# A change to a kernel

A Trainium2 kernel in Tile. Each change is traced through the code before it is run; then its result is given, and at the end why.

## The inputs

From the reference program:

~~~python
D_MODEL = 1024
BATCH = 1
SEQ = 256
DEPTH = 1
MEM_LEN = 256
CHUNK = 64
ML_HEADS = 4
ML_DV = D_MODEL // ML_HEADS
ML_DQK = ML_DV // 2
ML_QK_W = ML_HEADS * ML_DQK
ML_V_W = ML_HEADS * ML_DV
GDN_DK = 128
GDN_DV = 128
GDN_QK_HEADS = D_MODEL // GDN_DK
GDN_V_HEADS = 2 * GDN_QK_HEADS
GDN_QK_W = GDN_QK_HEADS * GDN_DK
GDN_V_W = GDN_V_HEADS * GDN_DV
GDN_CONV_CH = 2 * GDN_QK_W + GDN_V_W
CONV_K = 4
XA_HEADS = 4
XA_DH = D_MODEL // XA_HEADS
N_EXPERTS = 32
TOP_K = 4
D_EXPERT = D_MODEL
SWIGLU_LIMIT = 7.0
SWIGLU_ALPHA = 1.702
MOE_BLOCK = 256
DN_ALPHA = (2 * DEPTH) ** 0.25
DN_BETA = (8 * DEPTH) ** -0.25
LN_EPS = 1e-5
RMS_EPS = 1e-6
IN_SPLITS = (ML_QK_W, ML_QK_W, ML_V_W, ML_V_W, 2 * ML_HEADS,
             GDN_CONV_CH, GDN_V_W, GDN_V_HEADS, GDN_V_HEADS, D_MODEL, D_MODEL)
IN_W = sum(IN_SPLITS)
kernel_name = 'hybrid_mlstm_gdn_xattn_moe_deepnorm'
~~~

The reference program's inputs, by name, type and shape:

~~~text
x: float32 [1, 256, 1024]
mem: float32 [1, 256, 1024]
ln_in_g: float32 [1024]
ln_in_b: float32 [1024]
w_in: float32 [1, 1024, 11304]
ml_gate_bias: float32 [1, 8]
ml_norm_g: float32 [1, 1024]
gdn_conv_w: float32 [1, 4, 4096]
gdn_a_log: float32 [1, 16]
gdn_dt_bias: float32 [1, 16]
gdn_norm_g: float32 [1, 128]
w_branch_ml: float32 [1, 1024, 1024]
w_branch_gdn: float32 [1, 2048, 1024]
w_mix_out: float32 [1, 1024, 1024]
ln1_g: float32 [1, 1024]
ln1_b: float32 [1, 1024]
xa_wq: float32 [1, 1024, 1024]
xa_wk: float32 [1, 1024, 1024]
xa_wv: float32 [1, 1024, 1024]
xa_wo: float32 [1, 1024, 1024]
ln2_g: float32 [1, 1024]
ln2_b: float32 [1, 1024]
w_router: float32 [1, 1024, 32]
b_router: float32 [1, 32]
w_gu: float32 [1, 32, 1024, 2048]
b_gu: float32 [1, 32, 2048]
w_dn: float32 [1, 32, 1024, 1024]
b_dn: float32 [1, 32, 1024]
ln3_g: float32 [1, 1024]
ln3_b: float32 [1, 1024]
~~~

## The kernel

This version passes the check below. Parts that the changes do not touch are left out, as marked.

~~~python
from contextlib import ExitStack
import concourse.bass as bass
import concourse.tile as tile
from concourse import mybir
from concourse._compat import with_exitstack
F32 = mybir.dt.float32
F32R = mybir.dt.float32r
BF16 = mybir.dt.bfloat16
I32 = mybir.dt.int32
U32 = mybir.dt.uint32
AF = mybir.ActivationFunctionType
OP = mybir.AluOpType
AX = mybir.AxisListType
PSUM = bass.MemoryType.PSUM
DRAM = bass.MemoryType.DRAM
S = 256
D = 1024
KT = 8
CH = 64
NCH = S // CH
HQ = 8
HV = 16
MH = 4
NE = 32
CAP = 64
ALPHA = 2.0 ** 0.25
NEG = -1.0e30
RING = 21
ORD = "qqqkqkkkvvvvvvvvmmmmmmmm"
JY = 2
FILL = ["", "", "g", "", "u", ""]
IY = 4
R1 = 7
GB = 2
GR = 0
GK = 1
KD = (1, 0, 1, 0, 1, 1, 0, 1)
KS = 10
DS = 6
LN1Y = 2
GM_PRE = 3
R0 = 2
LY = 3
LY0 = 2
LY1 = 1
RY = [1, 0, 1, 1, 1, 2]
LK = 2
MQ0, MK0, MV0, MO0, MIF0 = 0, 512, 1024, 2048, 3072
CV0, GZ0, GA0, GM0, GG0 = 3080, 7176, 9224, 9256, 10280
class Block:
    def __init__(self, w2d, r0, c0, x, tm=False, first=True, last=True, evac=None, before=None, after=None):
        self.w2d, self.r0, self.c0, self.x, self.tm = w2d, r0, c0, x, tm
        self.first, self.last, self.evac, self.before, self.after = first, last, evac, before, after
        self.ps, self.half_evac = None, None
@with_exitstack
def tile_layer(ctx: ExitStack, tc: tile.TileContext, A, out, stop=None):
# ... lines 57 to 61 left out
    const = ctx.enter_context(tc.tile_pool(name="const", bufs=1))
    keep = ctx.enter_context(tc.tile_pool(name="keep", bufs=1))
    dram = ctx.enter_context(tc.tile_pool(name="dram", bufs=1, space=DRAM))
    pctx = ctx.enter_context(ExitStack())
    psum = pctx.enter_context(tc.tile_pool(name="psum", bufs=1, space=PSUM))
    sm = ctx.enter_context(tc.tile_pool(name="small", bufs=2))
    rctx = ctx.enter_context(ExitStack())
    wpool = rctx.enter_context(tc.tile_pool(name="wpool", bufs=1, side="right"))
    act1 = rctx.enter_context(tc.tile_pool(name="act1", bufs=6, side="right"))
    tctx = ctx.enter_context(ExitStack())
    TMP = [tctx.enter_context(tc.tile_pool(name="tmp", bufs=9, side="right"))]
    lctx = ctx.enter_context(ExitStack())
    act2 = lctx.enter_context(tc.tile_pool(name="act2", bufs=9))
    mk_pool = lctx.enter_context(tc.tile_pool(name="mix_small", bufs=1))
    def ps_proj(name):
        return psum.tile([128, 512], F32, name=name, tag="pp", bufs=3)
    def ps_misc(name):
        return psum.tile([128, 512], F32, name=name, tag="pt", bufs=5)
    def a1(shape, dt, name):
        return act1.tile(shape, dt, name=name, tag="a1")
    def a2(shape, dt, name):
        return act2.tile(shape, dt, name=name, tag="a2")
    def t2(shape, name, dt=F32):
        return TMP[-1].tile(shape, dt, name=name, tag="t2")
    def bcast_row(dst, ap1d):
        nc.gpsimd.dma_start(dst, bass.AP(tensor=ap1d.tensor, offset=ap1d.offset, ap=[[0, 128], [1, D]]))
    def dump(t):
        nc.sync.dma_start(out[0].rearrange("(t p) d -> p t d", p=128), t)
    blocks = []
    sides = []
    def load(b, by_cols=False):
        b.raw = wpool.tile([128, KT, 256], F32, name="w_raw", tag="w_raw", bufs=2)
        b.hi, b.lo = [], []
        for c in range(2 if by_cols else 0):
            cs = slice(c * 128, (c + 1) * 128)
            nc.sync.dma_start(b.raw[:, :, cs],
                              b.w2d[b.r0:b.r0 + D, b.c0 + c * 128:b.c0 + (c + 1) * 128].rearrange("(k p) c -> p k c", p=128))
        for kh in range(0 if by_cols else 2):
            r0 = b.r0 + kh * 512
            nc.sync.dma_start(b.raw[:, 4 * kh:4 * kh + 4],
                              b.w2d[r0:r0 + 512, b.c0:b.c0 + 256].rearrange("(k p) c -> p k c", p=128))
    def split_part(b, c):
        if b.tm:
            shape, raw = [128, 4, 256], b.raw[:, 4 * c:4 * c + 4]
        else:
            shape, raw = [128, KT, 128], b.raw[:, :, c * 128:(c + 1) * 128]
        sp = wpool.tile([128, 2] + shape[1:], F32R, name="w_sp", tag="w_sp", bufs=4)
        hi, lo = sp[:, 0], sp[:, 1]
        nc.scalar.copy(hi, raw)
        nc.vector.tensor_sub(lo, raw, hi)
        b.hi.append(hi)
        b.lo.append(lo)
    def half(b, c, ks=None):
        xh, xl = b.x
        if b.ps is None:
# ... lines 117 to 134 left out
    def step_sides():
        for g in list(sides):
            try:
                next(g)
            except StopIteration:
                sides.remove(g)
    def drain(g):
        if g in sides:
            for _ in g:
                pass
            sides.remove(g)
    def spawn(g):
        sides.append(g)
        try:
            next(g)
        except StopIteration:
            sides.remove(g)
        return g
    def run_blocks(seq, ahead=()):
        full = list(seq) + list(ahead)
        def get(i):
            return full[i] if i < len(full) else None
# ... lines 157 to 183 left out
    def evac_now(gen):
        for _ in gen:
            pass
    ident = const.tile([128, 128], F32, name="ident")
    imj = mk_pool.tile([128, 128], F32, name="imj")
    nc.gpsimd.iota(imj, pattern=[[1, 128]], base=0, channel_multiplier=-1, allow_small_or_imprecise_dtypes=True)
    nc.vector.tensor_scalar(ident, imj, 0.0, None, op0=OP.is_equal)
    ones = const.tile([128, 128], F32, name="ones")
    nc.vector.memset(ones, 1.0)
    eps_ln = const.tile([128, 1], F32, name="eps_ln")
    nc.vector.memset(eps_ln, 1e-5)
    tri = const.tile([128, 128], BF16, name="tri")
    nc.gpsimd.tensor_scalar(tri, imj, 0.0, None, op0=OP.is_gt)
    ones_b = const.tile([128, 128], BF16, name="ones_b")
    nc.gpsimd.memset(ones_b, 1.0)
    eps_rms = const.tile([128, 1], F32, name="eps_rms")
# ... lines 200 to 204 left out
    hres = keep.tile([128, 2, D], F32, name="hres")
    def affine_col(dst, src, g, b, on_act):
        if on_act:
            nc.scalar.activation(dst, src, AF.Identity, bias=b, scale=g)
        else:
            nc.vector.tensor_scalar(dst, src, g, b, op0=OP.mult, op1=OP.add)
# ... lines 211 to 226 left out
    def gen_affine(gb, g, b, n):
        bcast_row(gb[:, 0], g)
        bcast_row(gb[:, 1], b)
        for _ in range(n):
            yield
        for t in range(2):
            yield
            nc.vector.tensor_mul(hres[:, t], hres[:, t], gb[:, 0])
            yield
            nc.vector.tensor_add(hres[:, t], hres[:, t], gb[:, 1])
    def small_params():
        P = {}
        P["gb_r"] = t2([16, 128], "gb_r")
        for i, nm in enumerate(("ln_in_g", "ln_in_b")):
            nc.gpsimd.dma_start(P["gb_r"][8 * i:8 * i + 8], A[nm].rearrange("(k p) -> k p", p=128))
        rb = P["rb"] = mk_pool.tile([128, 2], F32, name="rb")
        nc.gpsimd.memset(rb, 0.0)
        def col(dst, ap, off, n, step):
            nc.gpsimd.dma_start(dst, bass.AP(tensor=ap.tensor, offset=ap.offset + off, ap=[[step, n], [1, 1]]))
        col(rb[0:4, 0:1], A["ml_gate_bias"], 0, 4, 1)
# ... lines 247 to 250 left out
        P["smif"] = mk_pool.tile([128, KT, 8], F32, name="smif")
        P["sgab"] = mk_pool.tile([128, KT, 32], F32, name="sgab")
# ... lines 253 to 260 left out
    P = small_params()
# ... lines 262 to 265 left out
    mask128 = mk_pool.tile([128, 128], F32, name="mask128")
    nc.vector.tensor_scalar(mask128, imj, 0.0, NEG, op0=OP.is_lt, op1=OP.mult)
    mask_t = mk_pool.tile([128, CH], F32, name="mask_t")
    mask_n = mk_pool.tile([128, CH], F32, name="mask_n")
# ... lines 270 to 273 left out
    sel_m = mk_pool.tile([MH, MH, 128], F32, name="sel_m")
    nc.vector.tensor_copy(sel_m, ident[:MH, :MH][:, :, None].to_broadcast([MH, MH, 128]))
    sel_p = a2([16, HQ, 2, 64], F32, "sel_p")
    r16 = mk_pool.tile([16, 2, HQ], F32, name="r16")
    nc.vector.tensor_copy(r16, ident[:16, :16].rearrange("r (p h) -> r p h", p=2))
    nc.vector.tensor_copy(sel_p, r16.rearrange("r p h -> r h p")[:, :, :, None].to_broadcast([16, HQ, 2, 64]))
    rst = mk_pool.tile([96, 2, 3, HQ], F32, name="rst")
# ... lines 281 to 283 left out
    sgn = mk_pool.tile([128, 1], F32, name="sgn")
# ... lines 285 to 297 left out
    kT_d = dram.tile([128, KT * S], F32, name="kT_d")
    memT_d = dram.tile([2, 128, KT * S], F32R, name="memT_d")
    C = {}
    def gen_ln_in():
        st = sm.tile([128, 2, 2, 6], F32, name="ln_st0")
        mv = sm.tile([128, 2, 4], F32, name="ln_mv0")
        for _ in range(LY0):
# ... lines 305 to 311 left out
        for _ in range(LY1):
# ... lines 313 to 315 left out
        pg = ps_misc("ps_gbin")
        nc.tensor.transpose(pg[:, :16], P["gb_r"], ident[:16, :16])
        gbc = mk_pool.tile([128, 16], F32, name="gbc_in")
        nc.vector.tensor_copy(gbc, pg[:, :16])
        for _ in range(LY):
            yield
        for i, _ in enumerate(transpose_split(hres, hT_hi, hT_lo, gbc)):
            if i % LK == LK - 1:
                yield
    def ev_xk(u):
        def f(ps):
            nc.scalar.copy(kT_sp[:, 2 * u:2 * u + 2], ps)
            if u == 3:
                for i, m in enumerate((memT_hi, memT_lo)):
                    nc.gpsimd.dma_start(memT_d[i], m.rearrange("p k t -> p (k t)"))
                nc.gpsimd.dma_start(kT_d, kT_sp.rearrange("p k t -> p (k t)"))
            return
            yield
        return f
    def gen_rows0():
        fac = C["fac"] = mk_pool.tile([128, 1], F32, name="fac")
# ... lines 337 to 343 left out
        cw = C["cw"] = mk_pool.tile([128, 4, 32], F32, name="cw")
        nc.vector.tensor_copy(cw, pv[:, 0:128].rearrange("p (j t) -> p j t", j=4))
        ng = C["ng"] = mk_pool.tile([128, 9], F32, name="ng")
# ... lines 347 to 349 left out
    def gen_rows():
# ... lines 351 to 356 left out
        stack = C["stack"] = mk_pool.tile([96, S], F32, name="stack")
        nc.vector.memset(stack, 0.0)
        L = slice(64, 112)
        R = a2([128, 8, S], F32, "row_tmp")
# ... lines 361 to 371 left out
        for _ in range(RY[0]):
# ... lines 373 to 376 left out
        for _ in range(RY[1]):
# ... lines 378 to 384 left out
        for _ in range(RY[2]):
# ... lines 386 to 390 left out
        for _ in range(RY[3]):
            yield
        gam = stack[0:16]
        pg = ps_misc("ps_gcol")[:, :NCH * 24].rearrange("p (c q h) -> p c q h", c=NCH, q=3)
# ... lines 395 to 398 left out
        gcol = C["gcol"] = mk_pool.tile([128, NCH, 3, HQ], F32, name="gcol")
        nc.vector.tensor_copy(gcol, pg)
        edec = C["edec"] = mk_pool.tile([128, NCH, HQ], F32, name="edec")
        nc.vector.tensor_sub(edec, gcol[:, :, 2], gcol[:, :, 0])
        nc.scalar.activation(edec, edec, AF.Exp)
        egam = C["egam"] = mk_pool.tile([128, NCH, HQ], F32, name="egam")
        nc.scalar.activation(egam, gcol[:, :, 0], AF.Exp)
        for _ in range(RY[4]):
# ... lines 407 to 410 left out
        mc = C["mc"] = mk_pool.tile([MH, S], F32, name="mc")
# ... lines 412 to 414 left out
        for _ in range(RY[5]):
# ... lines 416 to 425 left out
        egt = C["egt"] = mk_pool.tile([128, NCH, HV], F32, name="egt")
        nc.scalar.activation(egt, pe1, AF.Exp)
        mflo = C["mflo"] = mk_pool.tile([128, 2, MH], F32, name="mflo")
        nc.scalar.activation(mflo, pc[:, :, 1], AF.Exp, scale=-1.0)
        mcol = C["mcol"] = mk_pool.tile([128, 2, MH], F32, name="mcol")
# ... lines 431 to 455 left out
    ss = mk_pool.tile([128, NCH, 16], F32, name="ss")
    one_col = mk_pool.tile([128, 63], F32, name="one_col")
    nc.gpsimd.memset(one_col, 0.0)
    nc.gpsimd.memset(one_col[:, 31:32], 1.0)
    ss_sel = mk_pool.tile([64, 8, 2], F32, name="ss_sel")
# ... lines 461 to 464 left out
    b2 = mk_pool.tile([128, NCH, HQ], F32, name="b2")
    begam = mk_pool.tile([128, NCH, HQ], F32, name="begam")
    rbeta = mk_pool.tile([128, NCH, HQ], F32, name="rbeta")
    def conv_taps(ps, ch0):
        cw = C["cw"]
        y = t2([128, 2, S], "cv_y")
        for c in range(2):
            nc.scalar.activation(y[:, c], ps[:, c], AF.Copy, scale=cw[:, 3, ch0 + c:ch0 + c + 1])
        for j in range(1, 4):
            for c in range(2):
                nc.vector.scalar_tensor_tensor(y[:, c, j:], ps[:, c, :S - j], cw[:, 3 - j, ch0 + c:ch0 + c + 1],
                                               y[:, c, j:], op0=OP.mult, op1=OP.add)
        return y
# ... lines 478 to 525 left out
    def gen_kk():
        e_t, e_n, gcol = C["e_t"], C["e_n"], C["gcol"]
        yield
        t = sm.tile([128, NCH, HQ], F32, name="b2_t")
# ... lines 530 to 547 left out
    def gen_inv():
        a_n = C["e_n"]
        an2 = a_n.rearrange("p h c j -> p (h c) j")
        a_d = dram.tile([4, 32, 32, 32], F32, name="a_d")
# ... lines 552 to 561 left out
        for _ in range(4):
# ... lines 563 to 574 left out
        xt_d = dram.tile([4, 32, 32, 32], F32, name="xt_d")
        x_d = dram.tile([2, 32, 32, 32], F32, name="x_d")
# ... lines 577 to 587 left out
        for _ in range(IY):
# ... lines 589 to 627 left out
    oss = mk_pool.tile([128, NCH, HQ], F32, name="oss")
    def gen_scan():
# ... lines 630 to 633 left out
        for c in range(NCH):
            V = {}
            def key_state(g):
                gs = slice(4 * g, 4 * g + 4)
                p = ps_misc("ps_ks").rearrange("p (h d) -> p h d", h=4)
                for k in range(4):
                    for par in range(2):
                        nc.tensor.matmul(p[par * 64:par * 64 + 64, k], kq[g][:, k, c, 0], st[:, 4 * g + k, par],
                                         start=True, stop=True)
                t1 = t2([128, 4, 128], "sc_t")
                nc.vector.tensor_mul(t1, p, begam[:, c, gs][:, :, None].to_broadcast([128, 4, 128]))
                nc.vector.tensor_sub(vP[g][:, :, c], vP[g][:, :, c], t1)
# ... lines 646 to 705 left out
        t = sm.tile([128, NCH, HQ], F32, name="os_t")
# ... lines 707 to 721 left out
    M = {}
    def ev_mqk(u):
        def f(ps):
            if "qk" not in M:
                M["qk"] = a1([128, 2, MH, S], F32, "mqk")
            nc.scalar.activation(M["qk"][:, u // 2, 2 * (u % 2):2 * (u % 2) + 2], ps, AF.Copy,
                                 scale=1.0 if u < 2 else 128.0 ** -0.5)
            return
            yield
        return f
    def ev_mv(u):
        def f(ps):
            if "v" not in M:
                M["v"] = a1([128, 2, MH, 256], F32, "mvt")
            nc.scalar.copy(M["v"][:, :, u], ps)
            return
            yield
        return f
    def gen_mlstm():
        mqk, mvt, mc, mcol, mflo = M["qk"], M["v"], C["mc"], C["mcol"], C["mflo"]
        hm = M["h"] = a1([128, 2, D], F32, "hm")
        v4 = mk_pool.tile([128, 3, MH, 2], F32, name="ml_v")
        E = {}
# ... lines 745 to 791 left out
    def ev_gm(u):
        def f(ps):
            if "gm" not in M:
                M["gm"] = a1([128, KT, S], F32, "gm")
            nc.scalar.activation(M["gm"][:, 2 * u:2 * u + 2], ps, AF.Sigmoid)
            return
            yield
        return f
# ... lines 800 to 821 left out
    def ev_yml(u):
        def f(ps):
            m = M["gm"][:, 2 * u:2 * u + 2]
            nc.vector.tensor_mul(m, m, ps)
            return
            yield
        return f
    og = []
    def ev_gz(u):
        def f(ps):
            drain(C["scan"])
            if len(og) <= u // 4:
                og.append((a2([128, KT, S], F32R, f"og_hi{u // 4}"), a2([128, KT, S], F32R, f"og_lo{u // 4}")))
            sg = t2([128, 2, S], "gate_s")
            nc.scalar.activation(sg, ps, AF.Silu)
            hi, lo = og[u // 4]
            ks = slice(2 * (u % 4), 2 * (u % 4) + 2)
            nc.vector.tensor_mul(sg, sg, C["oT"][u // 4][:, ks])
            yield
            nc.scalar.copy(hi[:, ks], sg)
            nc.vector.tensor_sub(lo[:, ks], sg, hi[:, ks])
        return f
    mT = []
    def ev_gg(u):
        def f(ps):
            if "gg" not in M:
                M["gg"] = a1([128, 4, 2, S], F32, "gg")
            nc.scalar.activation(M["gg"][:, u], ps, AF.Sigmoid)
            return
            yield
        return f
    def ev_yg(u):
        def f(ps):
            if not mT:
                mT.extend([a1([128, KT, S], F32R, "mT_hi"), a1([128, KT, S], F32R, "mT_lo")])
            sg = M["gg"][:, u]
            ks = slice(2 * u, 2 * u + 2)
            for c in range(2):
                nc.vector.tensor_mul(sg[:, c], sg[:, c], ps[c])
            nc.vector.tensor_add(sg, sg, M["gm"][:, ks])
            nc.scalar.copy(mT[0][:, ks], sg)
            nc.vector.tensor_sub(mT[1][:, ks], sg, mT[0][:, ks])
            return
            yield
        return f
    LN = {}
    def ev_res(which, u):
        def f(ps, t=slice(0, 2)):
            if which not in LN:
                LN[which] = (sm.tile([128, 2, 4, 6], F32, name=f"ln_st{which}"), sm.tile([128, 2, 4], F32, name=f"ln_mv{which}"))
            cs = slice(u * 256, (u + 1) * 256)
            nc.vector.scalar_tensor_tensor(hres[:, t, cs], hres[:, t, cs], ALPHA, ps, op0=OP.mult, op1=OP.add)
            for i in (range(2) if isinstance(t, slice) else [t]):
                nc.vector.bn_stats(LN[which][0][:, i, u], hres[:, i, cs])
            return
            yield
        return f
    def ev_norm(which):
        def f(ps, t):
            for _ in ev_res(which, 3)(ps, t):
                pass
            st, mv = LN[which]
            nc.vector.bn_aggr(mv[:, t, 0:2], st[:, t])
            nc.scalar.activation(mv[:, t, 2:3], mv[:, t, 1:2], AF.Sqrt, bias=eps_ln)
            nc.vector.reciprocal(mv[:, t, 3:4], mv[:, t, 2:3])
            nc.vector.tensor_scalar(hres[:, t], hres[:, t], mv[:, t, 0:1], mv[:, t, 3:4], op0=OP.subtract, op1=OP.mult)
        return f
# ... lines 889 to 914 left out
    for i, _ in enumerate(transpose_split(mt, memT_hi, memT_lo)):
# ... lines 916 to 922 left out
    def start_kk():
        def g():
            yield from gen_kk()
            yield from gen_inv()
            while C.get("v_done", 0) < HQ:
                yield
            yield from gen_scan()
        C["scan"] = spawn(g())
    conv[KS].before = start_kk
    def start_decay():
        spawn(gen_decay())
# ... lines 934 to 959 left out
    XA = {}
    def load_mem2():
        for i in range(2):
            XA["m"] = XA.get("m", ()) + (a1([128, KT, S], F32R, f"memT2_{i}"),)
            nc.gpsimd.dma_start(XA["m"][i].rearrange("p k t -> p (k t)"), memT_d[i])
# ... lines 965 to 975 left out
    TMP.append(rctx.enter_context(tc.tile_pool(name="tmp2", bufs=7, side="right", reuse_waits="tile")))
    late = ctx.enter_context(tc.tile_pool(name="late", bufs=1, reuse_waits="tile"))
    ring1 = ctx.enter_context(tc.tile_pool(name="ring1", bufs=R1, reuse_waits="tile"))
    xctx = ctx.enter_context(ExitStack())
    xa2 = xctx.enter_context(tc.tile_pool(name="xa2", bufs=3, reuse_waits="tile"))
    def ax(shape, dt, name):
        return xa2.tile(shape, dt, name=name, tag="ax")
    W = {"n": 0, "pool2": None, "t": {}}
    LOADS = [(0, i) for i in range(8)]
    for e in range(1, NE + 1):
        LOADS += [(e, i) for i in range(8) if e < NE] + [(e - 1, i) for i in range(8, 12)]
    def load_expert_tile():
        n = W["n"]
        if n >= NE * 12:
            return
        W["n"] += 1
        e, i = LOADS[n]
        r = n if n < RING - 1 else (list(range(8)) + [RING - 1] + list(range(8, RING - 1)))[(n - RING + 1) % RING]
        if r < R1:
            w = ring1.tile([128, 2 * D], F32, name="ew1", tag="ew1")
        elif r < R1 + 6:
            w = a1([128, 2 * D], F32, "ew2")
        elif r < R1 + 8:
            w = wpool.tile([128, 2 * D], F32, name="ew3", tag="w_raw", bufs=2)
        elif r < R1 + 12:
            w = wpool.tile([128, 2 * D], F32, name="ew4", tag="w_sp", bufs=4)
        else:
            w = W["pool2"].tile([128, 2 * D], F32, name="ew5", tag="ew5")
        if i < 8:
            nc.sync.dma_start(w, A["w_gu"][0, e, i * 128:(i + 1) * 128, :])
        else:
            k = i - 8
            for q in range(2) if n == NE * 12 - 1 else [slice(0, 2)]:
                nc.sync.dma_start(w.rearrange("p (k c) -> p k c", k=2)[:, q],
                                  A["w_dn"][0, e, k * 256:(k + 1) * 256, :].rearrange("(p k) c -> p k c", k=2)[:, q])
        W["t"][e, i] = w
    gbr = late.tile([32, 128], F32, name="gbr")
    for i, nm in enumerate(("ln1_g", "ln1_b", "ln2_g", "ln2_b")):
        nc.gpsimd.dma_start(gbr[8 * i:8 * i + 8], A[nm].rearrange("o (k p) -> (o k) p", p=128))
    gbc = late.tile([128, 32], F32, name="gbc")
    wr = late.tile([128, KT, NE], F32, name="wr")
    nc.gpsimd.dma_start(wr, A["w_router"][0].rearrange("(k p) e -> p k e", p=128))
    br = late.tile([1, NE], F32, name="br")
    nc.gpsimd.dma_start(br, A["b_router"])
    bgu = late.tile([128, 512], F32, name="bgu")
    for g in range(4):
        nc.gpsimd.dma_start(bgu[g * 32:(g + 1) * 32], A["b_gu"][0, :, g * 512:(g + 1) * 512])
    bdn = late.tile([128, 512], F32, name="bdn")
# ... lines 1024 to 1026 left out
    io32 = late.tile([128, NE], F32, name="io32")
    nc.gpsimd.iota(io32, pattern=[[1, NE]], base=0, channel_multiplier=0, allow_small_or_imprecise_dtypes=True)
    io64 = late.tile([128, CAP], F32, name="io64")
    nc.gpsimd.iota(io64, pattern=[[1, CAP]], base=1, channel_multiplier=0, allow_small_or_imprecise_dtypes=True)
    def affine2(dst, src, k, on_act):
        affine_col(dst, src, gbc[:, 16 + k:17 + k], gbc[:, 24 + k:25 + k], on_act)
    def gen_ln1():
        pg2 = ps_misc("ps_g2")
        nc.tensor.transpose(pg2[:, :32], gbr, ident[:32, :32])
        nc.vector.tensor_copy(gbc, pg2[:, :32])
        hi = XA["h_hi"] = a1([128, KT, S], F32R, "h1T_hi")
        lo = XA["h_lo"] = a1([128, KT, S], F32R, "h1T_lo")
        for _ in range(LN1Y):
            yield
        yield from transpose_split(hres, hi, lo, gbc)
        kT = XA["kT"] = a1([128, KT, S], F32, "kT")
        nc.gpsimd.dma_start(kT.rearrange("p k t -> p (k t)"), kT_d)
        yield from gen_affine(ax([128, 2, D], F32, "ln1_gb"), A["ln1_g"], A["ln1_b"], 6)
    RT = {}
    def gen_router():
        pb = ps_misc("ps_rb")
        nc.tensor.matmul(pb[:NE, 0:1], br, ones[0:1, 0:1], start=True, stop=False)
        for k in range(KT):
            nc.tensor.matmul(pb[:NE, 0:1], wr[:, k], gbc[:, 24 + k:25 + k], start=False, stop=k == KT - 1)
        rb = RT["b"] = late.tile([NE, 1], F32, name="rbias")
        nc.vector.tensor_copy(rb, pb[:NE, 0:1])
# ... lines 1053 to 1060 left out
    def ev_xv(u):
        def f(ps):
            if "v" not in XA:
                XA["v"] = a1([128, 2, D], F32, "xv")
            nc.scalar.copy(XA["v"][:, :, u * 256:(u + 1) * 256], ps)
            return
            yield
        return f
    def attention(hd, q):
# ... lines 1070 to 1074 left out
        v4 = sm.tile([128, 2, 4], F32, name="x_v")
# ... lines 1076 to 1090 left out
        pT = t2([128, 2, S], "x_pT")
        nc.scalar.copy(pT, ppt)
        yield
        po = ps_misc("ps_xo").rearrange("p (d t) -> p d t", d=2)
        for d in range(2):
            for m in range(2):
                c0 = hd * 256 + d * 128
                nc.tensor.matmul(po[:, d], XA["v"][:, m, c0:c0 + 128], pT[:, m], start=m == 0, stop=m == 1)
        ks = slice(2 * hd, 2 * hd + 2)
        nc.scalar.copy(XA["o"][0][:, ks], po)
        nc.vector.tensor_sub(XA["o"][1][:, ks], po, XA["o"][0][:, ks])
    def ev_xq(u):
        def f(ps):
            q = t2([128, 2, S], "x_q")
            nc.scalar.activation(q, ps, AF.Copy, scale=1.0 / 16.0)
            yield
            yield from attention(u, q)
        return f
# ... lines 1109 to 1111 left out
    def fetch(to):
        def f():
            if W["n"] < to:
                load_expert_tile()
        return f
    def fetch_all(to):
        def f():
            while W["n"] < to:
                load_expert_tile()
        return f
    for b in xv_b + xq_b:
        b.before = fetch(R1)
# ... lines 1124 to 1126 left out
    run_blocks(xv_b[:3], att[:2])
    while "kT" not in XA:
        next(g_ln1)
    for b in xq_b:
# ... lines 1131 to 1134 left out
    for b in wo_b[:2]:
        b.ps = [(ps_proj if b is wo_b[0] else ps_misc)("ps_proj%d" % c)[:, :256] for c in range(2)]
    load(wo_b[2])
    fetch_all(4 + R1)()
# ... lines 1139 to 1149 left out
    for g in list(sides):
        drain(g)
    wo_b[2].ps = [(ps_misc if c else ps_proj)("ps_proj%d" % c)[:, :256] for c in range(2)]
    half(wo_b[2], 0, range(4))
    for u in range(2):
# ... lines 1155 to 1172 left out
    moe = ctx.enter_context(tc.tile_pool(name="moe", bufs=1, reuse_waits="tile"))
    W["pool2"] = ctx.enter_context(tc.tile_pool(name="ring4", bufs=RING - 12 - R1, reuse_waits="tile"))
    zT = W["pool2"].tile([128, KT, S], F32, name="zT", tag="ew5")
    fetch_all(RING - 1)()
    z = hres
    def to_zT(t, ps2):
        for kq in range(2):
            ps = ps2[kq].rearrange("p (k t) -> p k t", k=4)
            for k in range(4):
                kk = 4 * kq + k
                nc.tensor.transpose(ps[:, k], z[:, t, kk * 128:(kk + 1) * 128], ident)
            (nc.vector.tensor_copy if t and kq else nc.scalar.copy)(zT[:, 4 * kq:4 * kq + 4, t * 128:(t + 1) * 128], ps)
    def logits(t, ps):
        for k in range(KT):
            nc.tensor.matmul(ps[:NE, 0:128], RT["w"][:, k], zT[:, k, t * 128:(t + 1) * 128], start=k == 0, stop=k == KT - 1)
        row = t2([NE, 128], "lg_r")
        nc.scalar.activation(row, ps[:NE, 0:128], AF.Identity, bias=RT["b"])
        LT.append(row)
    LT = []
    def logits_t(t, ps):
        nc.tensor.transpose(ps[:, 256:256 + NE], LT[t], ident[:NE, :NE])
        return ps[:, 256:256 + NE]
# ... lines 1195 to 1197 left out
    psum = ctx.enter_context(tc.tile_pool(name="psum2", bufs=1, space=PSUM, reuse_waits="tile"))
    pacc = [[psum.tile([128, 512], F32, name=f"pacc{t}{n}") for n in range(2)] for t in range(2)]
    def ps_x(name):
        return psum.tile([128, 512], F32, name=name, tag="px", bufs=2)
    def ps_gu(name):
        return psum.tile([128, 512], F32, name=name, tag="pgu", bufs=2)
    top = moe.tile([128, 2, 8], F32, name="top")
    tix = moe.tile([128, 2, 8], U32, name="tix")
    oh4 = moe.tile([128, 2, 4, NE], F32, name="oh4")
    rtb = moe.tile([128, 2, NE], BF16, name="rtb")
    def residual(t, n):
        for k in range(4):
            nc.tensor.matmul(pacc[t][n][:, k * 128:(k + 1) * 128], zT[:, 4 * n + k, t * 128:(t + 1) * 128],
                             RT["dg"][n][:, k], start=k == 0, stop=False, skip_group_check=True)
    def gu_bias(e, i):
        w = ps_gu("ps_u" if i else "ps_g")
        for n in range(2):
            g = 2 * i + n
            nc.tensor.matmul(w[n * 64:n * 64 + 64],
                             ident[g * 32:(g + 1) * 32, g * 32 + e:g * 32 + e + 1].to_broadcast([NE, CAP]),
                             bgu[g * 32:(g + 1) * 32], start=True, stop=False,
                             tile_position=(g * 32, n * 64))
        return w
    gu0 = []
    def fill(i):
        for c in FILL[i]:
            if c in "gu":
                gu0.append(gu_bias(0, "gu".index(c)))
            else:
                residual(*divmod(int(c), 2))
    pos = moe.tile([128, 2, NE], F32, name="pos")
    EB = 2
    XG = {}
    def selection(b, t):
        if b not in XG:
            XG[b] = (moe.tile([128, 2, EB, CAP], F32, name="oh"), moe.tile([128, KT, EB, CAP], F32, name="xg"), {})
        nc.vector.tensor_tensor(XG[b][0][:, t], io64[:, None, :].to_broadcast([128, EB, CAP]),
                                pos[:, t, b * EB:(b + 1) * EB][:, :, None].to_broadcast([128, EB, CAP]), op=OP.is_equal)
    def gathered(b, t, ks):
        oh, xg, ps = XG[b]
        for k in ks:
            if k // 4 not in ps:
                ps[k // 4] = ps_x("ps_xg").rearrange("p (k e) -> p k e", k=4)
            nc.tensor.matmul(ps[k // 4][:, k % 4], z[:, t, k * 128:(k + 1) * 128], oh[:, t].rearrange("p e s -> p (e s)"),
                             start=t == 0 and k % 4 == 0, stop=t == 1, skip_group_check=True)
        if t:
            for k in ks:
                affine2(xg[:, k].rearrange("p e s -> p (e s)"), ps[k // 4][:, k % 4], k, bool(k % 2))
    def gather(b):
        for t in range(2):
            selection(b, t)
        for kp in range(2):
            for t in range(2):
                gathered(b, t, range(4 * kp, 4 * kp + 4))
    pp = pacc[1][1][:, :3 * NE].rearrange("p (t e) -> p t e", t=3)
    def choose(t, lg):
        nc.vector.max(top[:, t], lg)
        nc.vector.max_index(tix[:, t], top[:, t], lg)
        nc.vector.tensor_tensor(oh4[:, t], io32[:, None, :].to_broadcast([128, 4, NE]),
                                tix[:, t, 0:4][:, :, None].to_broadcast([128, 4, NE]), op=OP.is_equal)
        with nc.allow_low_precision("counts of 0 and 1"):
            nc.vector.tensor_reduce(rtb[:, t], oh4[:, t].rearrange("p k e -> p e k"), axis=AX.X, op=OP.add)
    def slots(t):
        nc.tensor.matmul(pp[:, t], tri, rtb[:, t], start=not t, stop=True, skip_group_check=True)
        nc.vector.scalar_tensor_tensor(pos[:, t], pp[:, t], 1.0, rtb[:, t], op0=OP.add, op1=OP.mult)
        selection(0, t)
    lgp = ps_x("ps_lg")
    logits(0, lgp)
    fill(0)
    to_zT(1, [ps_gu("ps_zT") for _ in range(2)])
    fill(1)
    choose(0, logits_t(0, lgp))
    lgp = ps_x("ps_lg")
    logits(1, lgp)
    slots(0)
    choose(1, logits_t(1, lgp))
    gathered(0, 0, range(4))
    fill(2)
    nc.tensor.matmul(pp[:, 1], ones_b, rtb[:, 0], start=True, stop=False, skip_group_check=True)
    if GB == 0:
        gathered(0, 0, range(4, 8))
# ... lines 1279 to 1287 left out
    def gather_rest():
        if GB == 3:
            gathered(0, 0, range(4, 8))
        gathered(0, 1, range(4, 8))
        for t in range(2):
            nc.tensor.matmul(pp[:, 2], ones_b, rtb[:, t], start=not t, stop=bool(t), skip_group_check=True)
        nc.scalar.copy(cnt, pp[:, 2])
    cnt = moe.tile([128, NE], F32, name="cnt")
    if GR < 0:
        gather_rest()
    w4 = moe.tile([128, 2, 4], F32, name="w4")
    wsum = moe.tile([128, 2, 2], F32, name="wsum")
    gate = moe.tile([128, 2, NE], F32, name="gate")
    ov = moe.tile([128, NE], F32, name="ov")
    zr32 = moe.tile([128, NE], F32, name="zr32")
    rank = moe.tile([128, NE], F32, name="rank")
    nov = moe.tile([1, 1], I32, name="nov")
    gov = moe.tile([128, 2, NE], F32, name="gov")
# ... lines 1306 to 1319 left out
    def gates_transposed():
        pgt = ps_x("ps_gT")
        gT = t2([128, S], "gT")
        g2 = t2([128, 2, 2, 64], "g2")
        nc.vector.memset(g2, ALPHA)
        nc.vector.tensor_copy(g2[:, :, :, 0:NE], gate[:, :, None, :].to_broadcast([128, 2, 2, NE]))
        for t in range(2):
            nc.tensor.transpose(pgt[:, t * 128:(t + 1) * 128], g2[:, t].rearrange("p a e -> p (a e)"), ident)
        nc.vector.tensor_copy(gT, pgt[:, :S])
        return gT
    def swiglu(pg, pu):
        g = t2([128, 512], "sw_g")
        nc.vector.tensor_scalar(g, pg, 7.0, None, op0=OP.min)
        sg = t2([128, 512], "sw_s")
        nc.scalar.activation(sg, g, AF.Sigmoid, scale=1.702)
        u = t2([128, 512], "sw_u")
        nc.vector.tensor_scalar(u, pu, 7.0, -7.0, op0=OP.min, op1=OP.max)
        nc.vector.scalar_tensor_tensor(g, u, 1.0, g, op0=OP.add, op1=OP.mult)
        nc.vector.tensor_mul(g, g, sg)
        return g
    def combine(e, ct, y, ts=range(2)):
        for t in ts:
            for n in range(2):
                q = slice(n * 64, n * 64 + 64)
                nc.tensor.matmul(pacc[t][n], ct[q, t * 128:(t + 1) * 128], y[q], start=False, stop=e == NE - 1,
                                 skip_group_check=True)
    st3 = moe.tile([128, 2, 2, 6], F32, name="ln_st3")
    mv3 = moe.tile([128, 2, 2], F32, name="ln_mv3")
    sd3 = moe.tile([128, 2], F32, name="ln_sd3")
    nb3 = moe.tile([128, 1], F32, name="ln_nb3")
    def last_norm(gb3, yo):
        def stats(t, n):
            nc.vector.bn_stats(st3[:, t, n], pacc[t][n])
            if n:
                nc.vector.bn_aggr(mv3[:, t], st3[:, t])
                nc.scalar.activation(sd3[:, t:t + 1], mv3[:, t, 1:2], AF.Sqrt, bias=eps_ln)
        def scaled(t, n):
            ns = slice(n * 512, (n + 1) * 512)
            nc.vector.scalar_tensor_tensor(yo[:, t, ns], pacc[t][n], mv3[:, t, 0:1], gb3[:, 0, ns],
                                           op0=OP.subtract, op1=OP.mult)
        def shifted(t, n):
            ns = slice(n * 512, (n + 1) * 512)
            nc.vector.scalar_tensor_tensor(yo[:, t, ns], yo[:, t, ns], sd3[:, t:t + 1], gb3[:, 1, ns],
                                           op0=OP.mult, op1=OP.add)
        def store(t, n):
            ns = slice(n * 512, (n + 1) * 512)
            nc.sync.dma_start(out[0, t * 128:(t + 1) * 128, ns], yo[:, t, ns])
        stats(0, 0)
        stats(0, 1)
        stats(1, 0)
        nc.vector.reciprocal(sd3[:, 0:1], sd3[:, 0:1])
        nc.vector.scalar_tensor_tensor(nb3, mv3[:, 0, 0:1], -1.0, sd3[:, 0:1], op0=OP.mult, op1=OP.mult)
        v = yo[:, 0, 0:512]
        nc.scalar.activation(v, pacc[0][0], AF.Identity, bias=nb3, scale=sd3[:, 0:1])
        nc.gpsimd.tensor_mul(v, v, gb3[:, 0, 0:512])
        nc.gpsimd.tensor_add(v, v, gb3[:, 1, 0:512])
        stats(1, 1)
        scaled(0, 1)
        nc.vector.reciprocal(sd3[:, 1:2], sd3[:, 1:2])
        shifted(0, 1)
        store(0, 1)
        store(0, 0)
        for n in range(2):
            scaled(1, n)
            shifted(1, n)
            store(1, n)
    def overflow(n_ov, cur, ovt, brow, ovw):
        hT, aT = ovt[:, 0], ovt[:, 1]
        sel = moe.tile([128, NE], F32, name="ov_sel")
        gc = moe.tile([128, 4], F32, name="ov_gc")
        scr = moe.tile([128, NE], F32, name="ov_scr")
        eid = moe.tile([1, 1], I32, name="ov_eid")
        with tc.If(n_ov > 0, preferred_fallthrough_block=False), tc.For_i(0, n_ov, 1):
            nc.vector.scalar_tensor_tensor(sel, rank, cur, ov, op0=OP.is_equal, op1=OP.mult)
            nc.vector.tensor_scalar(cur, cur, 1.0, None, op0=OP.add)
            for t in range(2):
                nc.vector.scalar_tensor_tensor(scr, gov[:, t], 1.0, sel, op0=OP.mult, op1=OP.mult,
                                               accum_out=gc[:, t:t + 1])
            nc.vector.scalar_tensor_tensor(scr, io32, 1.0, sel, op0=OP.mult, op1=OP.mult, accum_out=gc[:, 2:3])
            nc.vector.tensor_copy(eid, gc[0:1, 2:3])
            ev = nc.sync.value_load(eid[0:1, 0:1], min_val=0, max_val=NE - 1)
            nc.sync.dma_start(brow, A["b_gu"][0, bass.ds(ev, 1)])
            nw = 0
            for t in range(2):
                for k in range(0, KT, 4):
                    ps = ps_x("ov_hT")
                    for i in range(4):
                        nc.tensor.transpose(ps[:, i * 128:(i + 1) * 128], z[:, t, (k + i) * 128:(k + i + 1) * 128], ident)
                    for i in range(4):
                        affine2(hT[:, k + i], ps[:, i * 128:(i + 1) * 128], k + i, bool(i % 2))
                for j in range(2):
                    pgu = [ps_gu("ov_g"), ps_gu("ov_u")]
                    for i in range(2):
                        c0 = i * D + j * 512
                        nc.tensor.matmul(pgu[i], ones[0:1, :], brow[:, c0:c0 + 512], start=True, stop=False)
                    for k in range(KT):
                        w = ovw[nw % 2].rearrange("p (i c) -> p i c", i=2)[:, :, :512]
                        nw += 1
                        src = A["w_gu"][0, bass.ds(ev, 1), k * 128:(k + 1) * 128, :]
                        src = src.rearrange("o p (i c) -> p (o i) c", i=2)[:, :, j * 512:(j + 1) * 512]
                        nc.sync.dma_start(w, src)
                        for i in range(2):
                            nc.tensor.matmul(pgu[i], hT[:, k], w[:, i], start=False, stop=k == KT - 1)
                    a = swiglu(pgu[0], pgu[1])
                    pa = ps_x("ov_pa")
                    for b in range(4):
                        nc.tensor.transpose(pa[:, b * 128:(b + 1) * 128], a[:, b * 128:(b + 1) * 128], ident)
                    nc.scalar.copy(aT[:, 4 * j:4 * j + 4].rearrange("p b s -> p (b s)"), pa)
                py = [ps_gu("ov_y0"), ps_gu("ov_y1")]
                for k in range(KT):
                    w = ovw[nw % 2][:, :D]
                    nw += 1
                    nc.sync.dma_start(w, A["w_dn"][0, bass.ds(ev, 1), k * 128:(k + 1) * 128, :].rearrange("o p c -> (o p) c"))
                    for n in range(2):
                        nc.tensor.matmul(py[n], aT[:, k], w[:, n * 512:(n + 1) * 512], start=k == 0, stop=k == KT - 1)
                for n in range(2):
                    ysb = t2([128, 512], "ov_ys")
                    nc.scalar.activation(ysb, py[n], AF.Copy, scale=gc[:, t:t + 1])
                    nc.vector.tensor_add(pacc[t][n], pacc[t][n], ysb)
    def front(e):
        oh, xg = XG[e // EB][:2]
        ei = e % EB
        wt = W["t"]
        og = t2([128, 2, 2, CAP], "ohg")
        def gated():
            for t in range(2):
                nc.vector.tensor_scalar(og[:, t], oh[:, t, ei:ei + 1].to_broadcast([128, 2, CAP]),
                                        gate[:, t, e:e + 1], None, op0=OP.mult)
        if e:
            gated()
        pg, pu = [gu_bias(e, i) for i in range(2)] if e else gu0
        for k in range(KT):
            for w, c0 in ((pg, 0), (pu, D)):
                for n in range(2):
                    nc.tensor.matmul(w[n * 64:n * 64 + 64], xg[:, k, ei], wt[e, k][:, c0 + n * 512:c0 + (n + 1) * 512],
                                     start=False, stop=k == KT - 1)
            if e == 0:
                if k == GR:
                    gather_rest()
                if k == GK:
                    gates()
                    gated()
            if e == 0 and k == 4:
                gT = gates_transposed()
        if e == 0:
            for t in range(2):
                for n in range(2):
                    if str(2 * t + n) not in "".join(FILL):
                        residual(t, n)
        a = swiglu(pg, pu)
        if e == 0:
            for t in range(2):
                for n in range(2):
                    q = slice(n * 64, n * 64 + 33)
                    nc.tensor.matmul(pacc[t][n], gT[q, t * 128:(t + 1) * 128], bdn[q], start=False, stop=False,
                                     skip_group_check=True)
        return a, og
    def turn(a):
        pa = ps_x("ps_aT")
        av = a.rearrange("p (h q j) -> p h j q", h=2, j=2)
        for b in range(4):
            nc.tensor.transpose(pa[:, b * 128:(b + 1) * 128], av[:, b // 2, b % 2], ident)
        aT = t2([128, 4, 2, CAP], "aT")
        nc.scalar.copy(aT.rearrange("p b n s -> p (b n s)"), pa)
        return aT
    def scatter(og):
        pc = ps_x("ps_ct")
        for t in range(2):
            nc.tensor.transpose(pc[:, t * 128:(t + 1) * 128], og[:, t].rearrange("p a s -> p (a s)"), ident)
        ct = t2([128, S], "ct")
        nc.vector.tensor_copy(ct, pc[:, :S])
        return ct
    def down(e, aT):
        wt = W["t"]
        py = ps_x("ps_y")
        for k in range(KT):
            wd = wt[e, 8 + k // 2].rearrange("p (k c) -> p k c", k=2)[:, k % 2]
            for n in range(2):
                nc.tensor.matmul(py[n * 64:n * 64 + 64], aT[:, k % 4, k // 4], wd[:, n * 512:(n + 1) * 512],
                                 start=k == 0, stop=k == KT - 1)
        y = t2([128, 512], "y")
        nc.scalar.copy(y, py)
        return y
    aT = ct = None
    for e in range(NE):
        while W["n"] < min(NE * 12, 12 * e + 8 + RING - (e == 0)):
            load_expert_tile()
        if e == NE - 1:
            gb3 = ring1.tile([128, 2, D], F32, name="ln3_gb", tag="ew1")
            for i, nm in enumerate(("ln3_g", "ln3_b")):
                row = A[nm]
                nc.sync.dma_start(gb3[:, i], bass.AP(tensor=row.tensor, offset=row.offset, ap=[[0, 128], [1, D]]))
            n_ov = nc.values_load(nov[0:1, 0:1], min_val=0, max_val=NE)
            cur = moe.tile([128, 1], F32, name="cur")
            nc.vector.memset(cur, 1.0)
            yo = a1([128, 2, D], F32, "yo")
            ovt = a1([128, 2, KT, 128], F32, "ov_t")
            brow = a1([128, 2 * D], F32, "ov_b")[0:1]
            ovw = [a1([128, 2 * D], F32, "ov_w") for _ in range(2)]
        a, og = front(e)
        y = down(e - 1, aT) if e else None
        aT = turn(a)
        if e:
            combine(e - 1, ct, y)
        ct = scatter(og)
        if e % EB == EB - 1 and e + 1 < NE:
            gather(e // EB + 1)
    while W["n"] < NE * 12:
        load_expert_tile()
    combine(NE - 1, ct, down(NE - 1, aT))
    overflow(n_ov, cur, ovt, brow, ovw)
    last_norm(gb3, yo)
_INS = ['x', 'mem', 'ln_in_g', 'ln_in_b', 'w_in', 'ml_gate_bias', 'ml_norm_g', 'gdn_conv_w', 'gdn_a_log',
        'gdn_dt_bias', 'gdn_norm_g', 'w_branch_ml', 'w_branch_gdn', 'w_mix_out', 'ln1_g', 'ln1_b',
        'xa_wq', 'xa_wk', 'xa_wv', 'xa_wo', 'ln2_g', 'ln2_b', 'w_router', 'b_router', 'w_gu', 'b_gu',
        'w_dn', 'b_dn', 'ln3_g', 'ln3_b']
def kernel(**inputs):
    import numpy as _np
# ... lines 1538 to 1540 left out
    from concourse.bass_utils import run_bass_kernel_spmd as _run
    nc = _bacc.Bacc("TRN2", target_bir_lowering=False, num_devices=1)
    arrays, aps = {}, {}
    for name in _INS:
        a = _np.ascontiguousarray(inputs[name])
        arrays[f"in_{name}_dram"] = a
        aps[name] = nc.dram_tensor(f"in_{name}_dram", a.shape, _mybir.dt.from_np(a.dtype), kind="ExternalInput").ap()
    out = nc.dram_tensor("out_0_dram", (1, S, D), _mybir.dt.from_np(_np.dtype("float32")), kind="ExternalOutput").ap()
# ... lines 1549 to 1553 left out
~~~

## The check

Each version is built for the chip and then run in the instruction-level simulator with its race detector on. The run must end, and the outputs must be finite and agree with the reference within bounds. A version can fail by a data race, a semaphore race, a deadlock, NaN or inf, wrong values, a read of memory that it has not written, or a refusal by the build. The simulator fills memory that was never written with NaN and refuses most reads of bytes that still belong to an earlier tile. Tile gives a tile its slot at its first write; tiles of one tag take their slots in the order in which the code first writes them, while other ready work may be reordered; a deadlock over slots is found when the kernel is built. The race detector takes semaphore waits and drains, with what follows from them, as order. Queue order serves between TensorE's matmuls and transposes, except in the row-tile case below; on another engine it does not order a compute instruction's write after an earlier compute instruction's read, whatever the distance. It also counts as data races, when nothing orders them, two engines on one PSUM bank and 32-partition quadrant, reads included; two matmuls from different row tiles of one tiling mode into one bank and quadrant; and two Pool instructions in which different Q7 cores both read or both write the same 16 partitions, the cores being counted from each operand's start partition. A wait on an engine's compute instruction covers its earlier compute instructions. Most reads of SBUF or PSUM bytes last written under another tensor's name are refused, padding included.

## Change 1, to the kernel above

~~~diff
--- before.py
+++ after.py
@@ -1327,12 +1327,10 @@
             nc.tensor.transpose(pgt[:, t * 128:(t + 1) * 128], g2[:, t].rearrange("p a e -> p (a e)"), ident)
         nc.vector.tensor_copy(gT, pgt[:, :S])
         return gT
-    def swiglu(pg, pu):
-        g = t2([128, 512], "sw_g")
+    def swiglu(pg, pu, own=None):
+        g, sg, u = own or [t2([128, 512], "sw_" + c) for c in "gsu"]
         nc.vector.tensor_scalar(g, pg, 7.0, None, op0=OP.min)
-        sg = t2([128, 512], "sw_s")
         nc.scalar.activation(sg, g, AF.Sigmoid, scale=1.702)
-        u = t2([128, 512], "sw_u")
         nc.vector.tensor_scalar(u, pu, 7.0, -7.0, op0=OP.min, op1=OP.max)
         nc.vector.scalar_tensor_tensor(g, u, 1.0, g, op0=OP.add, op1=OP.mult)
         nc.vector.tensor_mul(g, g, sg)
@@ -1383,7 +1381,7 @@
             scaled(1, n)
             shifted(1, n)
             store(1, n)
-    def overflow(n_ov, cur, ovt, brow, ovw):
+    def overflow(n_ov, cur, ovt, brow, ovw, ovx):
         hT, aT = ovt[:, 0], ovt[:, 1]
         sel = moe.tile([128, NE], F32, name="ov_sel")
         gc = moe.tile([128, 4], F32, name="ov_gc")
@@ -1413,27 +1411,27 @@
                         c0 = i * D + j * 512
                         nc.tensor.matmul(pgu[i], ones[0:1, :], brow[:, c0:c0 + 512], start=True, stop=False)
                     for k in range(KT):
-                        w = ovw[nw % 2].rearrange("p (i c) -> p i c", i=2)[:, :, :512]
+                        w = ovw[:, nw % 2].rearrange("p (i c) -> p i c", i=2)
                         nw += 1
                         src = A["w_gu"][0, bass.ds(ev, 1), k * 128:(k + 1) * 128, :]
                         src = src.rearrange("o p (i c) -> p (o i) c", i=2)[:, :, j * 512:(j + 1) * 512]
                         nc.sync.dma_start(w, src)
                         for i in range(2):
                             nc.tensor.matmul(pgu[i], hT[:, k], w[:, i], start=False, stop=k == KT - 1)
-                    a = swiglu(pgu[0], pgu[1])
+                    a = swiglu(pgu[0], pgu[1], [ovx[:, i] for i in range(3)])
                     pa = ps_x("ov_pa")
                     for b in range(4):
                         nc.tensor.transpose(pa[:, b * 128:(b + 1) * 128], a[:, b * 128:(b + 1) * 128], ident)
                     nc.scalar.copy(aT[:, 4 * j:4 * j + 4].rearrange("p b s -> p (b s)"), pa)
                 py = [ps_gu("ov_y0"), ps_gu("ov_y1")]
                 for k in range(KT):
-                    w = ovw[nw % 2][:, :D]
+                    w = ovw[:, nw % 2]
                     nw += 1
                     nc.sync.dma_start(w, A["w_dn"][0, bass.ds(ev, 1), k * 128:(k + 1) * 128, :].rearrange("o p c -> (o p) c"))
                     for n in range(2):
                         nc.tensor.matmul(py[n], aT[:, k], w[:, n * 512:(n + 1) * 512], start=k == 0, stop=k == KT - 1)
                 for n in range(2):
-                    ysb = t2([128, 512], "ov_ys")
+                    ysb = ovx[:, 2 + n]
                     nc.scalar.activation(ysb, py[n], AF.Copy, scale=gc[:, t:t + 1])
                     nc.vector.tensor_add(pacc[t][n], pacc[t][n], ysb)
     def front(e):
@@ -1489,45 +1487,62 @@
         ct = t2([128, S], "ct")
         nc.vector.tensor_copy(ct, pc[:, :S])
         return ct
-    def down(e, aT):
+    def down(e, aT, py, ks=range(KT)):
         wt = W["t"]
-        py = ps_x("ps_y")
-        for k in range(KT):
+        for k in ks:
             wd = wt[e, 8 + k // 2].rearrange("p (k c) -> p k c", k=2)[:, k % 2]
             for n in range(2):
                 nc.tensor.matmul(py[n * 64:n * 64 + 64], aT[:, k % 4, k // 4], wd[:, n * 512:(n + 1) * 512],
                                  start=k == 0, stop=k == KT - 1)
+    def rows_out(py, last=False):
         y = t2([128, 512], "y")
-        nc.scalar.copy(y, py)
+        nc.scalar.copy(y[:, :256] if last else y, py[:, :256] if last else py)
+        if last:
+            nc.vector.tensor_copy(y[:, 256:], py[:, 256:])
         return y
     aT = ct = None
     for e in range(NE):
         while W["n"] < min(NE * 12, 12 * e + 8 + RING - (e == 0)):
             load_expert_tile()
-        if e == NE - 1:
-            gb3 = ring1.tile([128, 2, D], F32, name="ln3_gb", tag="ew1")
-            for i, nm in enumerate(("ln3_g", "ln3_b")):
-                row = A[nm]
-                nc.sync.dma_start(gb3[:, i], bass.AP(tensor=row.tensor, offset=row.offset, ap=[[0, 128], [1, D]]))
+        if e == NE // 2:
             n_ov = nc.values_load(nov[0:1, 0:1], min_val=0, max_val=NE)
             cur = moe.tile([128, 1], F32, name="cur")
             nc.vector.memset(cur, 1.0)
-            yo = a1([128, 2, D], F32, "yo")
-            ovt = a1([128, 2, KT, 128], F32, "ov_t")
-            brow = a1([128, 2 * D], F32, "ov_b")[0:1]
-            ovw = [a1([128, 2 * D], F32, "ov_w") for _ in range(2)]
+        if e == NE - 1:
+            break
         a, og = front(e)
-        y = down(e - 1, aT) if e else None
+        if e:
+            py = ps_x("ps_y")
+            down(e - 1, aT, py)
+            y = rows_out(py)
         aT = turn(a)
         if e:
             combine(e - 1, ct, y)
         ct = scatter(og)
         if e % EB == EB - 1 and e + 1 < NE:
             gather(e // EB + 1)
-    while W["n"] < NE * 12:
-        load_expert_tile()
-    combine(NE - 1, ct, down(NE - 1, aT))
-    overflow(n_ov, cur, ovt, brow, ovw)
+    gb3 = W["pool2"].tile([128, 2, D], F32, name="ln3_gb", tag="ew5")
+    for i, nm in enumerate(("ln3_g", "ln3_b")):
+        row = A[nm]
+        nc.sync.dma_start(gb3[:, i], bass.AP(tensor=row.tensor, offset=row.offset, ap=[[0, 128], [1, D]]))
+    ovt = a1([128, 2, KT, 128], F32, "ov_t")
+    brow = a1([128, 2 * D], F32, "ov_b")[0:1]
+    ovw = a1([128, 2, D], F32, "ov_w")
+    ovx = a1([128, 4, 512], F32, "ov_x")
+    overflow(n_ov, cur, ovt, brow, ovw, ovx)
+    a, og = front(NE - 1)
+    ct_l = scatter(og)
+    py = ps_x("ps_y")
+    down(NE - 2, aT, py, range(4))
+    aT_l = turn(a)
+    down(NE - 2, aT, py, range(4, KT))
+    y = rows_out(py)
+    py = ps_x("ps_y")
+    down(NE - 1, aT_l, py, range(2))
+    combine(NE - 2, ct, y)
+    down(NE - 1, aT_l, py, range(2, KT))
+    combine(NE - 1, ct_l, rows_out(py, True))
+    yo = a1([128, 2, D], F32, "yo")
     last_norm(gb3, yo)
 _INS = ['x', 'mem', 'ln_in_g', 'ln_in_b', 'w_in', 'ml_gate_bias', 'ml_norm_g', 'gdn_conv_w', 'gdn_a_log',
         'gdn_dt_bias', 'gdn_norm_g', 'w_branch_ml', 'w_branch_gdn', 'w_mix_out', 'ln1_g', 'ln1_b',
~~~

### Trace

1. The diff in order.
 - `swiglu` gains `own`; otherwise it makes three `t2` tiles from one list.
 - `overflow` gains `ovx`. `ovw` becomes one [128, 2, D] tile, and the `ysb` and swiglu tiles become `ovx[:, i]`.
 - `down` takes `py` and `ks`; `rows_out` copies out, on two engines when `last`.
 - `values_load` and `cur` move to e == 16; the loop breaks at e == 31.
 - `gb3` moves from tag ew1 to ew5. `overflow` runs before `front(31)`. The tail is unrolled with split `down` calls, and `yo` becomes the last a1 tile.

2. `swiglu`. `"sw_" + c for c in "gsu"` gives g, s, u, unpacked as `g, sg, u`. Slots come at first write, and the writes stay in the order g, sg, u, so the `t2` order is unchanged. With `own`, a three-item list is truthy. Closed.

3. `overflow` shapes. `ovw[:, nw % 2]` is [128, 1024]; with i=2 it becomes [128, 2, 512], which matches `src` of [128, 2, 512]. For w_dn, [128, 1024] meets 1024 columns. Each matmul moves 512 columns. Swiglu uses `ovx` 0..2 and `ysb` uses 2 and 3. Index 2 is shared by `u` and `ysb` 0, but `u` is last read inside swiglu, and Tile tracks the reuse within one tile. A [128, 4, 512] tile is 8 KiB per partition, the size of the weight tiles in a1.

4. All weights loaded before the break? At e=30 the bound is min(384, 360+8+21) = 384, so n reaches 384 there. The removed trailing `while` had nothing left to load.

5. Do the overflow tiles displace weights of expert 31? The list index is (n-20) mod 21. n=377..383 have index 0..6, hence ring1. The last six a1 tiles have index 7 and 9..13: n=363, 365, 366, 367, 368, 369. In LOADS, 356..363 are (30,0..7), 364..367 are (29,8..11), 368..375 are (31,0..7), 376..379 are (30,8..11) and 380..383 are (31,8..11). So a1 holds (30,7), (29,9..11), (31,0) and (31,1). Before `overflow`, front(30) and down(29) have been written, which frees four slots. `ovt`, `brow`, `ovw` and `ovx` are exactly four. A fifth tile there would have needed a slot whose reader comes later, but `yo` is first written in `last_norm`, after front(31). No slot cycle.

6. `gb3` on ew5. That tag has 21-12-7 = 2 slots: r=19 holds n=376, (30,8), and r=20 holds n=364, (29,8). down(29) ran in trip e=30, so `gb3` takes 364's slot while 376 stays for down(30). Its [128, 2, D] shape is 8 KiB, like the ring tile. The DMAs write all of it before `last_norm` reads it.

7. `n_ov` and `cur`. `nov` is produced by `gates`, called in front(0) at k == 1; its body is partly left out, so its writes are not judged. The load at e=16 comes after it. `cur` is memset once and only `overflow` changes it. Closed.

8. Is adding on VectorE into an open `pacc` group lost? `combine` later uses `start=False`. Residual matmuls and `combine(0..29)` have already written all 512 columns on all 128 partitions of each `pacc` bank, so the written-bits are set. By the Trainium skill's PSUM page, VectorE writes neither set nor clear those bits, and a matmul without first_mm accumulates onto engine-written data where the bit is set. So `combine(30)` and `combine(31)` add to the overflow result. Overflow's own starts (`ps_gu`, `ps_x`) fall in other banks. A synchronised mid-group read is allowed on the same page, and `pacc` matmuls carry `skip_group_check=True`. The sum's order changes only by rounding.

9. Tail by hand. After the break, `aT` and `ct` belong to expert 30 and `y` to 29, already combined. front(31) reads `XG[15]`, gathered at e=29. `og` is transposed into `ct_l`; down(30, 0..3), turn, and down(30, 4..7) follow. Start is k == 0 and stop is k == 7, each once. Then down(31, 0..1), `combine(30)`, down(31, 2..7) and `combine(31)` with stop. Every expert counts once.

10. px, two slots: `pc` in A, py30 in B, `pa` in A after the copy to `ct_l`, py31 in A after the copy to `aT_l`. The copy precedes the first py31 matmul, so no cycle. Open groups of `py`, `pa` and `pacc` lie in different banks, so no start clears another's bits.

11. `t2`, seven slots. Trip 30 writes og, g, sg, u, y29, aT30, ct30; the tail writes og31, g, sg, u, ct_l, aT_l, y30, y31. Would y30 need ct30's slot, whose release waits for `combine(30)`, which reads y30? A strict rotation would give that cycle: six tail tiles precede y30, and the seventh would land on ct30. Tile instead allocates from a pool of free slots. By y30, the slots of og31, sg31 and u31 are free (their readers, scatter and swiglu, come earlier), and g31 is free after turn. Only ct30, ct_l, aT_l and perhaps aT30 are live, at most four of seven. aT_l likewise finds a free slot while aT30 is still read. The cycle does not form on that rule, though this is the tightest point. Overflow no longer draws on `t2` while aT30 and ct30 are live.

12. `rows_out(py, True)`: ScalarE reads columns 0..255 and VectorE columns 256..511 of one bank, reads that would collide. Tile serialises any same-bank pair of two engines within a tensor. `gathered` relies on that same tracking, alternating `affine2` between ScalarE and VectorE on one bank. The two halves of y are disjoint SBUF columns, all written before `combine`.

13. Row tiles: in `combine`, bank `pacc[t][n]` receives only rows n*64.. of `ct`, so combine(30) and combine(31) use the same row tile in each bank. `down` contracts over all 128 rows, and its two column halves fall in different quadrants. No different-row-tile pair arises.

14. Weighing. No certain fault was found. The riskiest new access is the VectorE addition into `pacc` before the last two `combine` calls; `start=False` onto already-set bits closes it. The residual doubt is the `t2` slot for y30, closed by free-slot allocation. The forecast is a pass, with a slot deadlock as the main alternative.

Verdict before the run: it passes the check (chance of passing: 80 in 100).

### Result

The version passed the check. It also gave the right result on a Trainium2 chip.

## Why change 1 passed

A near version deadlocked:

~~~text
DeadlockException: Deadlock detected!
Tile sw_g_10596 (needed by I-10521, BassTileConditionalBlock from kernel.py::1392) is waiting for a slot of tag 't2' of pool 'tmp2' (bufs=7); only 2 of that tag's slots are held (by aT_10500, ct_10509), but this control-flow block can't start until as many are free as its body uses.
If the tiles on a line above must be live at the same time, raise bufs= for their tag or give some of them another tag.
  line 1565, in kernel: with _tile.TileContext(nc) as tc:
~~~

From that version to this one:

~~~diff
--- before.py
+++ after.py
@@ -1328,10 +1328,8 @@
         nc.vector.tensor_copy(gT, pgt[:, :S])
         return gT
-    def swiglu(pg, pu):
-        g = t2([128, 512], "sw_g")
+    def swiglu(pg, pu, own=None):
+        g, sg, u = own or [t2([128, 512], "sw_" + c) for c in "gsu"]
         nc.vector.tensor_scalar(g, pg, 7.0, None, op0=OP.min)
-        sg = t2([128, 512], "sw_s")
         nc.scalar.activation(sg, g, AF.Sigmoid, scale=1.702)
-        u = t2([128, 512], "sw_u")
         nc.vector.tensor_scalar(u, pu, 7.0, -7.0, op0=OP.min, op1=OP.max)
         nc.vector.scalar_tensor_tensor(g, u, 1.0, g, op0=OP.add, op1=OP.mult)
@@ -1384,5 +1382,5 @@
             shifted(1, n)
             store(1, n)
-    def overflow(n_ov, cur, ovt, brow, ovw):
+    def overflow(n_ov, cur, ovt, brow, ovw, ovx):
         hT, aT = ovt[:, 0], ovt[:, 1]
         sel = moe.tile([128, NE], F32, name="ov_sel")
@@ -1421,5 +1419,5 @@
                         for i in range(2):
                             nc.tensor.matmul(pgu[i], hT[:, k], w[:, i], start=False, stop=k == KT - 1)
-                    a = swiglu(pgu[0], pgu[1])
+                    a = swiglu(pgu[0], pgu[1], [ovx[:, i] for i in range(3)])
                     pa = ps_x("ov_pa")
                     for b in range(4):
@@ -1434,5 +1432,5 @@
                         nc.tensor.matmul(py[n], aT[:, k], w[:, n * 512:(n + 1) * 512], start=k == 0, stop=k == KT - 1)
                 for n in range(2):
-                    ysb = t2([128, 512], "ov_ys")
+                    ysb = ovx[:, 2 + n]
                     nc.scalar.activation(ysb, py[n], AF.Copy, scale=gc[:, t:t + 1])
                     nc.vector.tensor_add(pacc[t][n], pacc[t][n], ysb)
@@ -1531,5 +1529,6 @@
     brow = a1([128, 2 * D], F32, "ov_b")[0:1]
     ovw = a1([128, 2, D], F32, "ov_w")
-    overflow(n_ov, cur, ovt, brow, ovw)
+    ovx = a1([128, 4, 512], F32, "ov_x")
+    overflow(n_ov, cur, ovt, brow, ovw, ovx)
     a, og = front(NE - 1)
     ct_l = scatter(og)
~~~

The easiest place to break is the point where `overflow(n_ov, cur, ovt, brow, ovw, ovx)` now stands. It was last before `last_norm`, after `combine(NE - 1, ...)`, when no `t2` tile was still awaited. It now stands between trip 30 and `front(NE - 1)`, while `aT` and `ct` wait for `down(NE - 2, ...)` and `combine(NE - 2, ct, y)`.

The near version kept `swiglu(pgu[0], pgu[1])` and `ysb = t2([128, 512], "ov_ys")` inside `tc.If`/`tc.For_i`. The unrolled body writes 2 × (2 × 3 + 2) = 16 `t2` tiles. Its message gives the deciding rule: the block cannot start until as many slots are free as its body uses. Held were `aT_10500` and `ct_10509`, likely expert 30's, leaving 5 of 7 free. Their readers follow the block, so neither side could move.

`ovx = a1([128, 4, 512], F32, "ov_x")`, with the list passed to `swiglu` and `ysb = ovx[:, 2 + n]`, removes every `t2` tile from the body. The body's four `a1` tiles fit: by then front(30) and down(29) free (30,7) and (29,9..11), while only (31,0) and (31,1) stay held. `yo` is written later.

The trace in hindsight. The forecast was right. The recounts hold: n = 363 and 365 to 369 in `a1`, 364 and 376 in `ew5`, six tail `t2` tiles before `y30`.

The deciding fact is the last sentence of step 11, "Overflow no longer draws on `t2` while aT30 and ct30 are live", with step 5's four freed slots. It came as an aside: the whole-block slot rule was missing, and steps 11 and 14 placed the deadlock risk at `y30` and the top risk at the `pacc` addition.

The pass settles `y30`'s slot, which step 11 rested on free-slot allocation. Whether any overflow trip ran is not shown, so step 8's addition inside the loop remains not run as far as the page tells. Step 7 left `gates` unjudged.

To carry over. When a Tile control-flow block is moved earlier, count for each tag the slots its whole body uses against those held by tiles that are read after the block; it starts only when enough are free.
